# A change to a kernel

A Trainium2 kernel in raw Bass. Each change is traced through the code before it is run; then its result is given, and at the end why.

## The inputs

From the reference program:

~~~python
D_MODEL = 1024
BATCH = 1
SEQ = 1024
DEPTH = 1
DEC_BATCH = 1
DEC_SEQ = 512
PAST_LEN = 128
MIX_WIDTH = D_MODEL
HEAD_DIM = 64
D_FOURIER = MIX_WIDTH // 2
D_LRU = MIX_WIDTH - D_FOURIER
N_FOURIER_HEADS = D_FOURIER // HEAD_DIM
N_LRU_HEADS = D_LRU // HEAD_DIM
D_IN = D_FOURIER + 2 * D_LRU
CONV_WIDTH = 4
CONV_PAD_LEFT = 2
CONV_PAD_RIGHT = CONV_WIDTH - 1 - CONV_PAD_LEFT
LRU_C = 8.0
D_FF = 4 * D_MODEL
N_MOD = 6
EPS = 1e-6
kernel_name = "hybrid_fnet_rglru_adaln_encoder"
_drawn_inputs = setup_inputs
def setup_inputs(seed: int = 0) -> dict:
    key = jax.random.key(seed)
    ks = jax.random.split(key, 24)
    f32 = jnp.float32
    nrm = lambda k, shape, scale: (jax.random.normal(k, shape, f32) * scale).astype(f32)
    a0 = jax.random.uniform(ks[18], (DEPTH, 2, D_LRU), f32, 0.9, 0.999)
    return {
        "x_prompt": nrm(ks[0], (BATCH, SEQ, D_MODEL), 1.0),
        "x_sample": nrm(ks[1], (DEC_BATCH, DEC_SEQ, D_MODEL), 1.0),
        "c_prompt": nrm(ks[2], (BATCH, D_MODEL), 1.0),
        "c_sample": nrm(ks[3], (DEC_BATCH, D_MODEL), 1.0),
        "g_mix": 1.0 + nrm(ks[4], (DEPTH, D_MODEL), 0.02),
        "g_mlp": 1.0 + nrm(ks[5], (DEPTH, D_MODEL), 0.02),
        "w_mod": nrm(ks[6], (DEPTH, D_MODEL, N_MOD * D_MODEL), 0.5 * D_MODEL ** -0.5),
        "b_mod": nrm(ks[7], (DEPTH, N_MOD * D_MODEL), 0.02),
        "w_in": nrm(ks[8], (DEPTH, D_MODEL, D_IN), D_MODEL ** -0.5),
        "w_fourier": nrm(ks[9], (DEPTH, N_FOURIER_HEADS, HEAD_DIM, HEAD_DIM), HEAD_DIM ** -0.5),
        "conv_w": nrm(ks[10], (DEPTH, CONV_WIDTH, D_LRU), 0.5),
        "conv_b": nrm(ks[11], (DEPTH, D_LRU), 0.02),
        "w_rgate": nrm(ks[12], (DEPTH, 2, N_LRU_HEADS, HEAD_DIM, HEAD_DIM), HEAD_DIM ** -0.5),
        "b_rgate": nrm(ks[13], (DEPTH, 2, N_LRU_HEADS, HEAD_DIM), 0.02),
        "w_igate": nrm(ks[14], (DEPTH, 2, N_LRU_HEADS, HEAD_DIM, HEAD_DIM), HEAD_DIM ** -0.5),
        "b_igate": nrm(ks[15], (DEPTH, 2, N_LRU_HEADS, HEAD_DIM), 0.02),
        "lru_lambda": jnp.log(a0) - jnp.log1p(-a0),
        "w_out": nrm(ks[16], (DEPTH, MIX_WIDTH, D_MODEL), MIX_WIDTH ** -0.5),
        "w_ff1": nrm(ks[17], (DEPTH, D_MODEL, D_FF), D_MODEL ** -0.5),
        "w_ff2": nrm(ks[19], (DEPTH, D_FF, D_MODEL), D_FF ** -0.5),
        "g_final": 1.0 + nrm(ks[20], (D_MODEL,), 0.02),
    }
def setup_inputs(seed=0):
    import zlib
    import numpy as np
    out = dict(_drawn_inputs(seed))
    spreads = {}
    factors = {'g_mix': 8.0,
     'g_mlp': 18.057,
     'conv_b': 3.863,
     'b_rgate': 23.038,
     'b_igate': 8.0,
     'g_final': 8.049}
    for name, (base, spread) in spreads.items():
        noise = np.random.default_rng([zlib.crc32(name.encode()), seed]).standard_normal(out[name].shape)
        drawn = base * np.exp(spread * noise) if base else spread * noise
        out[name] = __import__('jax').numpy.asarray(drawn.astype(out[name].dtype))
    for name, factor in factors.items():
        out[name] = (out[name] * factor).astype(out[name].dtype)
    return out
~~~

## The kernel

This version passes the check below. Parts that the changes do not touch are left out, as marked.

~~~python
from contextlib import ExitStack
import numpy as np
import concourse.bass as bass
from concourse import mybir
F32 = mybir.dt.float32
F32R = mybir.dt.float32r
ALU = mybir.AluOpType
ACT = mybir.ActivationFunctionType
AX = mybir.AxisListType
P = 128
CH = 512
SEQS = (1024, 512)
OFFS = (0, 1024)
T = sum(SEQS)
NCH = T // CH
SEQ_OF = (0, 0, 1)
D = 1024
KD = D // P
DF = 512
FT = DF // P
HEAD = 64
DFF = 4096
FB = 256
NB = DFF // FB
JB = FB // P
EPS = 1e-6
LRU_C = 8.0
NMOD = 6
NTILE = 3 * FT
TILES = [FT + j // 2 if j % 2 == 0 else 2 * FT + j // 2 for j in range(2 * FT)] + list(range(FT))
PADL, PADR = 2, 1
UPAD = (0, PADL + SEQS[0] + PADR)
UPADW = UPAD[1] + PADL + SEQS[1] + PADR
V_C = 0
V_BMOD = V_C + 2 * KD
V_GMIX = V_BMOD + NMOD * KD
V_GMLP = V_GMIX + KD
V_GFIN = V_GMLP + KD
V_CONVW = V_GFIN + KD
V_CONVB = V_CONVW + 4 * FT
V_BR = V_CONVB + FT
V_BI = V_BR + 2 * FT
V_LAM = V_BI + 2 * FT
NV = V_LAM + 2 * FT
SHIFT1, SCALE1, GATE1, SHIFT2, SCALE2, GATE2 = range(NMOD)
def build_encoder(nc, vec_d, xT_d, w_mod_d, w_in_d, w_gate_d, w_four_d, w_out_d, w_ff1_d, w_ff2_d,
                  dft_head_d, dft_seq_d, yT_d):
    ctx = ExitStack()
    def sem(name):
        return ctx.enter_context(nc.semaphore(name))
    base = (nc.sbuf_base + 31) // 32 * 32
    at = {}
    def place(name, shape, dtype, offset):
        at[name] = offset
        return nc.alloc_sbuf_tensor_at(name, shape, dtype, offset=offset)
    cur = [base]
    def fixed(name, shape, dtype=F32):
        t = place(name, shape, dtype, cur[0])
        cur[0] += (4 * int(np.prod(shape[1:])) + 31) // 32 * 32
        return t
    vec = fixed("vec", [P, NV])
    ones = fixed("ones", [P, P])
    ident = fixed("ident", [P, P])
    dft_head = fixed("dft_head", [P, 2, P])
    c_sig = fixed("c_sig", [P, 2 * KD])
    c_silu = fixed("c_silu", [P, KD, 32])
    mod = fixed("mod", [P, NMOD, KD, 2])
    amp1 = fixed("amp1", [P, KD, 2])
    amp2 = fixed("amp2", [P, KD, 2])
    eps = fixed("eps", [P, 1])
    decay = fixed("decay", [P, 2, 2 * FT])
    sp = fixed("sp", [P, 6, 2 * FT])
# ... lines 73 to 77 left out
    A0 = cur[0]
    QT = 4 * T
    HALF = FT * QT
# ... lines 81 to 87 left out
    def hi(c, k):
        return (hi_f, hi_r)[k // FT][:, c, k % FT, :]
    def lo(c, k):
        return (lo_f, lo_r)[k // FT][:, c, k % FT, :]
# ... lines 92 to 101 left out
    s0 = W0 + HALF + (4 * UPADW + 31) // 32 * 32
    mod_raw = place("mod_raw", [P, 2, 2048], F32, s0)
# ... lines 104 to 106 left out
    mod_row = place("mod_row", [P, CH], F32, s0 + 16384)
    s1 = s0 + 16384 + 2048
    win_hi = [place(f"win_hi{i}", [P, KD, P], F32R, s1 + 8192 * i) for i in range(2)]
    win_lo = [place(f"win_lo{i}", [P, KD, P], F32R, s1 + 8192 * i + 4096) for i in range(2)]
# ... lines 111 to 115 left out
    wg_raw = place("wg_raw", [P, 4 * P], F32, s3 + 4096)
    assert s3 + 6144 <= nc.sbuf_usable_end
    sq8 = place("sq8", [P, KD, CH], F32, W0)
    sq8_other = place("sq8_other", [P, KD, CH], F32, A0 + 65536)
    diag_first = place("diag_first", [P, CH], F32, W0 + 16384)
    diag_last = place("diag_last", [P, CH], F32, W0 + 32768)
    mod_first = place("mod_first", [P, KD, 2048], F32, A0)
    wf_raw = place("wf_raw", [P, FT * P], F32, s3 + 4096)
    u_f = [place("u_f0", [P, T], F32, s0 + 10240), place("u_f1", [P, T], F32, W0 + HALF),
           place("u_f2", [P, T], F32, X0 + 6 * QT), place("u_f3", [P, T], F32, X0 + 7 * QT)]
    HT = T // 2
    HOFF = (0, SEQS[0] // 2)
# ... lines 128 to 139 left out
    WO_ORDER = (0, 1, 2, 4, 5, 3, 11, 6, 7, 12, 13, 14, 15, 8, 9, 10)
# ... lines 141 to 147 left out
    n_acc = place("n_acc", [P, CH], F32, s2 + 2048)
# ... lines 149 to 157 left out
    bank = [ctx.enter_context(nc.psum_tensor(f"bank{i}", [P, CH], F32)) for i in range(8)]
    GB, MB, NBK = (4, 5, 7), 6, 7
    ld_vec, ld_dft, ld_win, ld_wg, ld_wf, ld_tab, ld_w12 = map(
        sem, ("ld_vec", "ld_dft", "ld_win", "ld_wg", "ld_wf", "ld_tab", "ld_w12"))
    ld_x = [sem(f"ld_x{c}") for c in range(NCH)]
    ld_first = [sem(f"ld_first{k}") for k in range(KD)]
    ld_mod = [sem(f"ld_mod{i}") for i in range(2)]
    ld_wo = [sem(f"ld_wo{i}") for i in range(3)]
    st_y = [sem(f"st_y{i}") for i in range(4)]
# ... lines 167 to 174 left out
    sq_done = sem("sq_done")
    sq_added = sem("sq_added")
    sq_added_p = sem("sq_added_p")
    amp_set = sem("amp_set")
# ... lines 179 to 183 left out
    xn_done = sem("xn_done")
    h_done = sem("h_done")
    hhi_done = sem("hhi_done")
    hlo_done = sem("hlo_done")
    hlo_done_p = sem("hlo_done_p")
    mod_mm = sem("mod_mm")
    mod_rows = sem("mod_rows")
    mod_tr = sem("mod_tr")
    mod_cols = sem("mod_cols")
    win_hi_done, win_lo_done = sem("win_hi_done"), sem("win_lo_done")
    wg_hi_done, wg_lo_done = sem("wg_hi_done"), sem("wg_lo_done")
    in_mm = sem("in_mm")
# ... lines 196 to 228 left out
    y_done = sem("y_done")
    def after(eng, s, value):
        if not isinstance(value, int) or value > 0:
            eng.wait_ge(s, value)
    NLOAD = NCH * KD
    NN = NCH
    def shared(n):
        return n < NN or n >= 2 * NN
    def adds_v(n):
        return sum(3 if shared(m) else KD - 1 for m in range(n))
    def adds_p(n):
        return sum(3 if shared(m) else 0 for m in range(n))
    def squares(n):
        return sq8_other if n == 1 else sq8
    def norm_bank(n):
        return bank[(4, 5, 3)[n] if n < NN else NBK if n < 2 * NN else n - 2 * NN]
    def norm_diag(n):
        return diag_first if n < NN else n_acc if n < 2 * NN else diag_last
    def gates_after(j, c):
        f, r = divmod(NCH * j + c - (2 * NCH - 1), 2 * NCH)
        return (2 * f + r // 2, r % 2) if 0 <= f < FT and r < 4 else None
    def mod_steps_after(j):
        return range(KD + 2 * j, KD + 2 * j + 2) if j < KD else ()
    LRU_ALL = 2 * FT
    MIX_ORDER = (2, 3, 0, 1)
    MOD_AFTER = {(5, 0): 1, (9, 1): 2}
    AB_AFTER = 2 * FT + 1
    block = ctx.enter_context(nc.Block())
    @block.sync
    def _(sp):
        sp.dma_start(vec[:], vec_d).then_inc(ld_vec, 16)
        for c in range(NCH):
            sp.dma_start(x[:, c, :, :], xT_d[:, c * CH:(c + 1) * CH].rearrange("(k p) n -> p k n", p=P)
                         ).then_inc(ld_x[c], 16)
        sp.dma_start(win_raw[:], w_in_d[TILES[0]]).then_inc(ld_win, 16)
        sp.dma_start(dft_head[:], dft_head_d).then_inc(ld_dft, 16)
        for k in range(KD):
            sp.dma_start(mod_first[:, k, :], w_mod_d[k * P:(k + 1) * P, 0:2048]).then_inc(ld_first[k], 16)
        def load_mod(s):
            r, k = divmod(s, KD)
            if s >= KD + 2:
                sp.wait_ge(mod_mm, s - 1)
            sp.dma_start(mod_raw[:, s % 2, :], w_mod_d[k * P:(k + 1) * P, r * 2048:(r + 1) * 2048]
                         ).then_inc(ld_mod[s % 2], 16)
        sp.dma_start(wg_raw[:], w_gate_d[0]).then_inc(ld_wg, 16)
        for j in range(NTILE):
            if j + 1 < NTILE:
                sp.wait_ge(win_lo_done, j + 1)
                sp.dma_start(win_raw[:], w_in_d[TILES[j + 1]]).then_inc(ld_win, 16)
            for s in mod_steps_after(j):
# ... lines 279 to 288 left out
        def load_wo(i):
            if i < 3:
                sp.wait_ge(fold_lo_done, 3)
            else:
                sp.wait_ge(wo_lo_done, i - 2)
            half, d = divmod(WO_ORDER[i], KD)
            k0 = FT * (1 - half)
            sp.dma_start(wo_raw[i % 3][:], w_out_d[d, :, k0 * P:(k0 + FT) * P]).then_inc(ld_wo[i % 3], 16)
# ... lines 297 to 327 left out
    def _(pe):
        def three(out, w_hi, w_lo, v_hi, v_lo, first, last):
            pe.matmul(out, w_lo, v_hi, start=first, stop=False)
            pe.matmul(out, w_hi, v_lo, start=False, stop=False)
            return pe.matmul(out, w_hi, v_hi, start=False, stop=last)
        def norm_sum(n):
            pe.wait_ge(sq_added, adds_v(n + 1))
            if shared(n):
                pe.wait_ge(sq_added_p, adds_p(n + 1))
            if NN < n < 2 * NN:
                pe.wait_ge(xn_done, n * KD)
            parts = [squares(n)[:, 0, :], squares(n)[:, 4, :]] if shared(n) else [n_acc[:]]
            for b in range(4):
                for i, part in enumerate(parts):
                    m = pe.matmul(norm_bank(n)[:, b:b + 1], part[:, b * P:(b + 1) * P], ones[:, 0:1],
                                  start=(i == 0), stop=(i == len(parts) - 1))
            m.then_inc(norm_mm, 1)
        def norm_spread(n):
            pe.wait_ge(rstd_done, n + 1)
            pe.matmul(norm_bank(n)[:], ones[:], norm_diag(n)[:], start=True, stop=True).then_inc(norm_bc, 1)
        def mod_step(s):
            r, k = divmod(s, KD)
            if k == 0 and r > 0:
                pe.wait_ge(mod_rows, r)
            if r == 0:
                pe.wait_ge(ld_first[k], 16)
                w = mod_first[:, k, :]
            else:
                pe.wait_ge(ld_mod[s % 2], 16 * ((s - KD) // 2 + 1))
                w = mod_raw[:, s % 2, :]
            for q in range(4):
                m = pe.matmul(bank[MB][32 * q:32 * q + 32, :], c_silu[:, k, :],
                              w[:, q * CH:(q + 1) * CH], start=(k == 0), stop=(k == KD - 1),
                              skip_group_check=True)
            m.then_inc(mod_mm, 1)
        def mod_transpose(r):
            pe.wait_ge(mod_rows, r + 1)
            after(pe, gate_sig, (0, LRU_ALL // 2, LRU_ALL)[r] * 2 * NCH)
            for b in range(4):
                m = pe.transpose(bank[NBK][:, b * P:(b + 1) * P], mod_row[:, b * P:(b + 1) * P], ident[:])
            m.then_inc(mod_tr, 1)
        def in_tile(j, c):
            n = NCH * j + c
            if n >= 4:
                pe.wait_ge(in_evac, n - 3)
            elif n == 3:
                pe.wait_ge(xn_done, NLOAD)
            pe.wait_ge(win_lo_done, j + 1)
            for k in range(KD):
                if j == 0:
                    pe.wait_ge((hlo_done, hlo_done_p)[k % 2], c * KD // 2 + k // 2 + 1)
                m = three(bank[n % 4][:], win_hi[j % 2][:, k, :], win_lo[j % 2][:, k, :], hi(c, k), lo(c, k),
                          k == 0, k == KD - 1)
            m.then_inc(in_mm, 1)
        def gates(g, gate):
            f, d = divmod(g, 2)
            pe.wait_ge(wg_lo_done, f + 1)
            pe.wait_ge(conv_done, f + 1)
            if g == 0:
                pe.wait_ge(xn_done, NLOAD)
            pe.wait_ge(mod_cols, 1 if g < LRU_ALL // 2 else 2)
            for c in range(NCH):
                after(pe, gate_sig, (2 * g + gate - 1) * NCH + c + 1)
                cols = slice(c * CH, (c + 1) * CH)
                three(bank[GB[c]][:], wg_hi[:, 2 * d + gate, :], wg_lo[:, 2 * d + gate, :],
                      uc_hi[:, cols], uc_lo[:, cols], True, True).then_inc(gate_mm, 1)
        pe.wait_ge(const_set, 4)
        for n in range(NN - 1):
            norm_sum(n)
            norm_spread(n)
        pe.wait_ge(silu_c, 1)
        for s in range(KD):
            mod_step(s)
            if s == 3:
                norm_sum(NN - 1)
            elif s == 4:
                norm_spread(NN - 1)
        mod_transpose(0)
        for j in range(NTILE):
            for c in range(NCH):
                in_tile(j, c)
                if gates_after(j, c):
                    gates(*gates_after(j, c))
                if (j, c) in MOD_AFTER:
# ... lines 412 to 414 left out
            if j == AB_AFTER:
                pe.wait_ge(ld_dft, 16)
                pe.wait_ge(ld_wf, 16)
                pe.wait_ge(gate_sig, 2 * NCH * LRU_ALL)
                for t in range(2):
                    m = pe.matmul(bank[GB[t]][:], dft_head[:, t, :], wf_raw[:], start=True, stop=True)
                m.then_inc(ab_mm, 1)
        BP, BQ, BS, BE, BO, BT = 0, 1, 2, 3, 4, 5
        def pq(f):
            if f == 0:
                pe.wait_ge(in_evac, NCH * NTILE)
                pe.wait_ge(ab_set, 1)
                pe.wait_ge(mod_cols, 3)
            else:
                pe.wait_ge(pq_lo_done, 3 * f)
            pe.wait_ge(fold_lo_done, f + 1)
# ... lines 431 to 438 left out
        def edge_products():
            pe.wait_ge(edge_done, FT)
            for f in range(FT):
                m = pe.matmul(bank[NBK][:, 4 * f:4 * f + 4], a_f32[:, f, :], edge[:, f, :], start=True, stop=True)
            m.then_inc(edge_mm, 1)
# ... lines 444 to 471 left out
        def out_half(c, d, half, b, first, last):
            for kk in range(FT):
                k = FT * (1 - half) + kk
                q = half * KD + d
                m = three(bank[b][:], wo_hi[q][:, kk, :], wo_lo[q][:, kk, :], hi(c, k), lo(c, k),
                          first and kk == 0, last and kk == FT - 1)
            return m
# ... lines 479 to 545 left out
    def _(act):
# ... lines 547 to 567 left out
        def root(n):
            act.wait_ge(norm_mm, n + 1)
            after(act, rstd_done, n)
            act.activation(sd[:], norm_bank(n)[:, 0:4], ACT.Sqrt, bias=eps[:], scale=1.0 / D
                           ).then_inc(sd_done, 1)
        def split_win_hi(j):
            act.wait_ge(ld_win, 16 * (j + 1))
            if j >= 2:
                act.wait_ge(in_mm, NCH * (j - 1))
            act.activation(win_hi[j % 2][:].rearrange("p k m -> p (k m)"), win_raw[:], ACT.Copy
                           ).then_inc(win_hi_done, 1)
        def split_wg_hi(f):
            act.wait_ge(ld_wg, 16 * (f + 1))
            after(act, gate_mm, 4 * NCH * f)
            act.activation(wg_hi[:].rearrange("p g m -> p (g m)"), wg_raw[:], ACT.Copy).then_inc(wg_hi_done, 1)
        act.wait_ge(ld_vec, 16)
        act.activation(c_sig[:], vec[:, V_C:V_C + 2 * KD], ACT.Sigmoid).then_inc(sig_c, 1)
        act.wait_ge(lam_abs, 1)
        act.activation(sp[:, 1, :], sp[:, 0, :], ACT.Exp, scale=-1.0).then_inc(lam_exp, 1)
# ... lines 587 to 591 left out
                    root(n - 1)
        root(NN - 1)
        split_win_hi(0)
        def mod_copy(r):
            act.wait_ge(mod_mm, KD * (r + 1))
            if r > 0:
                act.wait_ge(mod_tr, r)
            act.activation(mod_row[:], bank[MB][:], ACT.Copy).then_inc(mod_rows, 1)
        mod_copy(0)
        act.wait_ge(mod_cols, 1)
        act.wait_ge(amp_set, 1)
        for c in range(NCH):
            s = SEQ_OF[c]
            for k in range(KD):
                act.wait_ge(xn_done, c * KD + k + 1)
                act.activation(x[:, c, k, :], x[:, c, k, :], ACT.Identity, bias=mod[:, SHIFT1, k, s:s + 1],
                               scale=amp1[:, k, s:s + 1]).then_inc(h_done, 1)
            if c == 1:
                split_win_hi(1)
        act.wait_ge(hlo_done, NLOAD // 2)
        act.wait_ge(hlo_done_p, NLOAD // 2)
        split_wg_hi(0)
        def evac_in(j):
            for c in range(NCH):
                n = NCH * j + c
                act.wait_ge(in_mm, n + 1)
                src = bank[n % 4][:]
                cols = slice(c * CH, (c + 1) * CH)
                if j < 2 * FT and j % 2 == 0:
                    s = SEQ_OF[c]
                    after(act, conv_done, j // 2)
                    o = UPAD[s] + PADL + c * CH - OFFS[s]
                    act.activation(u_pad[:, o:o + CH], src, ACT.Copy).then_inc(in_evac, 1)
                elif j < 2 * FT:
                    act.activation(yr[:, j // 2, cols], src, ACT.Gelu_apprx_tanh).then_inc(in_evac, 1)
                else:
                    f = j - 2 * FT
                    if f == 0:
                        act.wait_ge(mod_mm, 3 * KD)
                    if f == 1:
                        act.wait_ge(conv_done, FT)
                    if f > 1:
                        act.wait_ge(gate_mm, 2 * NCH * LRU_ALL)
                    act.activation(u_f[f][:, cols], src, ACT.Copy).then_inc(in_evac, 1)
                if c == 1 and 0 < j < NTILE - 1:
                    split_win_hi(j + 1)
# ... lines 638 to 646 left out
                elif n >= 2 * NCH and gates_after(*divmod(n - 1, NCH)):
                    lru_sqrt(gates_after(*divmod(n - 1, NCH))[0])
                if (j, c) in ((4, 0), (8, 0)):
                    mod_copy(j // 4)
        def gate_sigmoids(g, gate):
            f, d = divmod(g, 2)
            dst, col = ((rr, V_BR), (ii, V_BI))[gate]
            after(act, (lru_m2, lru_scan)[gate], g)
            for c in range(NCH):
                act.wait_ge(gate_mm, (2 * g + gate) * NCH + c + 1)
                b = vec[:, col + d * FT + f:col + d * FT + f + 1]
                act.activation(dst[:, c * CH:(c + 1) * CH], bank[GB[c]][:], ACT.Sigmoid, bias=b
                               ).then_inc(gate_sig, 1)
        def lru_coefficients(g):
            f, d = divmod(g, 2)
            act.wait_ge(gate_sig, (2 * g + 1) * NCH)
            act.wait_ge(decay_set, 1)
            w = d * FT + f
            act.activation(aa[:], rr[:], ACT.Exp, scale=decay[:, 0, w:w + 1]).then_inc(lru_a, 1)
            act.wait_ge(lru_a, g + 1)
            act.activation(rr[:], rr[:], ACT.Tanh, scale=decay[:, 1, w:w + 1]).then_inc(lru_t, 1)
            after(act, lru_done, f)
            act.activation(qq[:], aa[:], ACT.Square).then_inc(lru_q, 1)
        def lru_sqrt(g):
            act.wait_ge(lru_m2, g + 1)
            act.activation(qq[:], qq[:], ACT.Sqrt).then_inc(lru_m, 1)
        def fold_split_hi(f):
            act.wait_ge(fold_done, f + 1)
            if f > 1:
                act.wait_ge(pq_mm, 2 * (f - 1))
            elif f == 1:
                act.wait_ge(in_mm, NCH * NTILE)
            else:
                act.wait_ge(lru_done, FT)
            act.activation(fold_hi[f % 2][:].rearrange("p t n -> p (t n)"),
                           fold[f][:].rearrange("p t n -> p (t n)"), ACT.Copy).then_inc(fold_hi_done, 1)
# ... lines 683 to 706 left out
        def pq_split_hi(f):
            b = f % 2
            if f == 0:
                act.wait_ge(in_mm, NCH * NTILE)
            elif f == 1:
                act.wait_ge(mixr_lo, FT * NCH // 2)
            else:
                act.wait_ge(eo_mm, 2 * (f - 1))
            act.wait_ge(pq_mm, 2 * f + 2)
            for i in range(3):
                act.activation(pq_hi[b][:, i, :], bank[i][:], ACT.Copy,
                               scale=SEQS[0 if i < 2 else 1] ** -0.5).then_inc(pq_hi_done, 1)
# ... lines 719 to 731 left out
        def copy_e(f):
            act.wait_ge(bias_done, 1)
            for s in range(2):
                act.wait_ge(eo_mm, 2 * f + s + 1)
                after(act, eo_done, 3 * (f - 1) + 1 + 2 * s)
                src = bank[3][:] if s == 0 else bank[5][:, 0:256]
                h = SEQS[s] // 2
                for sign in range(2):
                    act.activation(e_sb[s][:, sign:h:2], src[:, sign::2], ACT.Identity,
                                   bias=bias_e[:, f, s, sign:sign + 1]).then_inc(e_done, 1)
# ... lines 742 to 744 left out
        def table_hi(rows):
            for i in rows:
                act.activation(tab_hi[:, i // 4, i % 4, :], tab_raw[:, i, :], ACT.Copy).then_inc(tab_hi_done, 1)
# ... lines 748 to 770 left out
        def modulate(n):
            c = n % NN
            s = SEQ_OF[c]
            for k in range(KD):
                m = n * KD + k
                act.wait_ge(xn_done, m + 1)
                act.activation(hi(c, k), n_t[k % 2][:], ACT.Identity, bias=mod[:, SHIFT2, k, s:s + 1]
                               ).then_inc(hhi_done, 1)
# ... lines 779 to 802 left out
        def hidden(b, c):
            for j in range(JB):
                i = JB * c + j
                n = JB * NCH * b + i
                act.wait_ge(ff1_mm, n + 1)
                after(act, hid_lo_done, n - 1)
                act.activation(tmp[j][:], bank[i % 3][:], ACT.Relu).then_inc(ff1_relu, 1)
                act.wait_ge(ff1_relu, n + 1)
                act.activation(tmp[j][:], tmp[j][:], ACT.Square).then_inc(ff1_sq, 1)
                act.wait_ge(ff1_sq, n + 1)
                act.activation(hid_hi[:, c, j, :], tmp[j][:], ACT.Copy).then_inc(hid_hi_done, 1)
        def mlp_block(b, first=False, last=False):
            hidden(b, 0)
            if first:
                modulate(2 * NN - 1)
            split_w(b, 1)
            hidden(b, 1)
            hidden(b, 2)
            if not last:
                split_w(b + 1, 0)
# ... lines 823 to 831 left out
    def _(dve):
        own = [0]
        def chain(ins):
            own[0] += 1
            ins.then_inc(dve_own, 1)
            dve.wait_ge(dve_own, own[0])
        def add_square(n, k):
            i = adds_v(n) + (k - 5 if shared(n) else k - 1)
            acc, sq = (squares(n)[:, 4, :], squares(n)[:, k, :]) if shared(n) else (n_acc[:], n_sq[k % 2][:])
            after(dve, sq_added, i)
            dve.wait_ge(sq_done, n * KD + k + 1)
            dve.tensor_tensor(acc, acc, sq, ALU.add).then_inc(sq_added, 1)
        def rstd(n):
            dve.wait_ge(sd_done, n + 1)
            chain(dve.reciprocal(rc[:], sd[:]))
            after(dve, norm_bc, n)
            for b in range(4):
                m = dve.tensor_scalar(norm_diag(n)[:, b * P:(b + 1) * P], ident[:], rc[:, b:b + 1], None, ALU.mult)
            m.then_inc(rstd_done, 1)
        def amplitude(dst, g, scale):
            for s in range(2):
                m = dve.scalar_tensor_tensor(dst[:, :, s], mod[:, scale, :, s], 1.0, vec[:, g:g + KD], ALU.add,
                                             ALU.mult)
            m.then_inc(amp_set, 1)
        def mod_columns(r):
            dve.wait_ge(mod_tr, r + 1)
            src = bank[NBK][:].rearrange("p (b i h s) -> p i h b s", b=4, i=2, h=2)
            bm = vec[:, V_BMOD + 2 * r * KD:V_BMOD + 2 * (r + 1) * KD].rearrange("p (i h b) -> p i h b", i=2, h=2)
            dst = mod[:, 2 * r:2 * r + 2, :, :].rearrange("p i (h b) s -> p i h b s", h=2)
            for s in range(2):
                for i in range(2):
                    m = dve.tensor_tensor(dst[:, i, :, :, s], src[:, i, :, :, s], bm[:, i], ALU.add)
            m.then_inc(mod_cols, 1)
            dve.wait_ge(mod_cols, r + 1)
        dve.wait_ge(ld_vec, 16)
        dve.wait_ge(const_set, 4)
        lam = vec[:, V_LAM:V_LAM + 2 * FT]
        chain(dve.tensor_scalar(sp[:, 2, :], lam, -1.0, None, ALU.mult))
        chain(dve.tensor_tensor(sp[:, 0, :], lam, sp[:, 2, :], ALU.max))
        dve.sem_inc(lam_abs, 1)
# ... lines 872 to 887 left out
        dve.tensor_scalar(decay[:, 0, :], sp[:, 5, :], -LRU_C, None, ALU.mult)
        dve.tensor_scalar(decay[:, 1, :], sp[:, 5, :], LRU_C, None, ALU.mult).then_inc(decay_set, 1)
        def x_rstd(n):
            dve.wait_ge(norm_bc, n + 1)
            for k in range(KD):
                dve.tensor_tensor(x[:, n, k, :], x[:, n, k, :], norm_bank(n)[:], ALU.mult).then_inc(xn_done, 1)
        for n in range(NN):
            for k in range(5, KD):
                add_square(n, k)
            rstd(n)
            if n > 0:
                x_rstd(n - 1)
        x_rstd(NN - 1)
        mod_columns(0)
        amplitude(amp1, V_GMIX, SCALE1)
        dve.wait_ge(mod_mm, KD)
        for c in range(NCH):
            for k in range(0, KD, 2):
                for i in (k, k + 1):
                    dve.wait_ge(h_done, c * KD + i + 1)
                    dve.tensor_copy(hi(c, i), x[:, c, i, :]).then_inc(hhi_done, 1)
                dve.wait_ge(hhi_done, c * KD + k + 1)
                dve.tensor_tensor(lo(c, k), x[:, c, k, :], hi(c, k), ALU.subtract).then_inc(hlo_done, 1)
        def conv(f):
            dve.wait_ge(in_evac, NCH * (2 * f + 1))
            after(dve, lru_ix, 2 * f)
            after(dve, gate_mm, 4 * NCH * f)
            w = [vec[:, V_CONVW + t * FT + f:V_CONVW + t * FT + f + 1] for t in range(4)]
            b = vec[:, V_CONVB + f:V_CONVB + f + 1]
            for t in range(4):
                for s in range(2):
                    src = u_pad[:, UPAD[s] + t:UPAD[s] + t + SEQS[s]]
                    dst = uc[:, OFFS[s]:OFFS[s] + SEQS[s]]
                    if t == 0:
                        m = dve.tensor_scalar(dst, src, w[0], b, ALU.mult, ALU.add)
                    else:
                        m = dve.scalar_tensor_tensor(dst, src, w[t], dst, ALU.mult, ALU.add)
                chain(m)
        def conv_split():
            chain(dve.tensor_copy(uc_hi[:], uc[:]))
            dve.tensor_tensor(uc_lo[:], uc[:], uc_hi[:], ALU.subtract).then_inc(conv_done, 1)
        def lru_input(g):
            dve.wait_ge(gate_sig, 2 * NCH * (g + 1))
            dve.tensor_tensor(ii[:], ii[:], uc[:], ALU.mult).then_inc(lru_ix, 1)
        def lru_root(g):
            dve.wait_ge(lru_q, g + 1)
            chain(dve.scalar_tensor_tensor(qq[:], qq[:], 1.0, rr[:], ALU.add, ALU.mult))
            dve.tensor_scalar(qq[:], qq[:], 0.0, None, ALU.max).then_inc(lru_m2, 1)
# ... lines 936 to 972 left out
        def edges(f):
            dve.wait_ge(in_evac, NCH * (2 * FT + f + 1))
            for s in range(2):
                u = u_f[f][:, OFFS[s]:OFFS[s] + SEQS[s]]
                dve.tensor_copy(edge[:, f, 2 * s:2 * s + 1], u[:, SEQS[s] // 2:SEQS[s] // 2 + 1])
                m = dve.tensor_reduce(alt[:, s, :], u.rearrange("p (n t) -> p t n", t=2), AX.X, ALU.add)
            chain(m)
            for s in range(2):
                m = dve.tensor_tensor(edge[:, f, 2 * s + 1:2 * s + 2], alt[:, s, 0:1], alt[:, s, 1:2], ALU.subtract)
            m.then_inc(edge_done, 1)
            dve.wait_ge(edge_done, f + 1)
# ... lines 984 to 1000 left out
        def fold_split_lo(f):
            dve.wait_ge(fold_hi_done, f + 1)
            dve.tensor_tensor(fold_lo[f % 2][:].rearrange("p t n -> p (t n)"),
                              fold[f][:].rearrange("p t n -> p (t n)"),
                              fold_hi[f % 2][:].rearrange("p t n -> p (t n)"), ALU.subtract).then_inc(fold_lo_done, 1)
        def mix_split_hi(tiles):
            for f in tiles:
                for c in range(NCH):
                    dve.tensor_copy(hi_r[:, c, f, :], yr[:, f, c * CH:(c + 1) * CH]).then_inc(mixr_hi, 1)
        def pq_split_lo(f):
            b = f % 2
            for i in range(3):
                dve.wait_ge(pq_hi_done, 3 * f + i + 1)
                dve.scalar_tensor_tensor(pq_lo[b][:, i, :], bank[i][:], SEQS[0 if i < 2 else 1] ** -0.5,
                                         pq_hi[b][:, i, :], ALU.mult, ALU.subtract).then_inc(pq_lo_done, 1)
# ... lines 1016 to 1040 left out
        def table_lo(rows):
            for i in rows:
                dve.wait_ge(tab_hi_done, i + 1)
                dve.tensor_tensor(tab_lo[:, i // 4, i % 4, :], tab_raw[:, i, :], tab_hi[:, i // 4, i % 4, :],
                                  ALU.subtract).then_inc(tab_lo_done, 1)
# ... lines 1046 to 1093 left out
        def hidden_lo(b, c):
            for j in range(JB):
                n = JB * NCH * b + JB * c + j
                dve.wait_ge(hid_hi_done, n + 1)
                dve.tensor_tensor(hid_lo[:, c, j, :], tmp[j][:], hid_hi[:, c, j, :], ALU.subtract
                                  ).then_inc(hid_lo_done, 1)
        def mlp_block(b, first=False, last=False):
# ... lines 1101 to 1105 left out
            for c in range(NCH):
                s = SEQ_OF[c]
                for d in range(KD):
                    n = KD * c + d
                    dve.wait_ge(ff2_mm, NCH * KD * b + n + 1)
                    dve.scalar_tensor_tensor(x[:, c, d, :], bank[3 + n % 4][:], mod[:, GATE2, d, s:s + 1],
                                             x[:, c, d, :], ALU.mult, ALU.add).then_inc(ff2_evac, 1)
                    if last:
                        if d > 5:
                            add_square(2 * NN + c, d - 1)
                        if c > 0 and d == 1:
                            rstd(2 * NN + c - 1)
                        if c > 0:
                            final(c - 1, {2: (0,), 3: (1, 2), 4: (3, 4), 5: (5, 6), 6: (7,)}.get(d, ()))
                if last:
                    add_square(2 * NN + c, KD - 1)
        def final(c, tiles):
            for k in tiles:
                dve.wait_ge(norm_bc, 2 * NN + c + 1)
                dve.scalar_tensor_tensor(x[:, c, k, :], x[:, c, k, :], vec[:, V_GFIN + k:V_GFIN + k + 1],
                                         norm_bank(2 * NN + c)[:], ALU.mult, ALU.mult).then_inc(y_done, 1)
        mlp_block(0, first=True)
        with dve.Fori(1, NB - 1) as b:
# ... lines 1129 to 1133 left out
    def _(pool):
# ... lines 1135 to 1145 left out
        def split_win_lo(j):
            pool.wait_ge(win_hi_done, j + 1)
            pool.tensor_tensor(win_lo[j % 2][:].rearrange("p k m -> p (k m)"), win_raw[:],
                               win_hi[j % 2][:].rearrange("p k m -> p (k m)"), ALU.subtract
                               ).then_inc(win_lo_done, 1)
        def add_squares(n):
            for k in range(1, 4):
                i = adds_p(n) + k - 1
                after(pool, sq_added_p, i)
                pool.wait_ge(sq_done, n * KD + k + 1)
                pool.tensor_tensor(squares(n)[:, 0, :], squares(n)[:, 0, :], squares(n)[:, k, :], ALU.add).then_inc(sq_added_p, 1)
        for n in range(NN):
            add_squares(n)
        split_win_lo(0)
        for c in range(NCH):
            for k in range(1, KD, 2):
                pool.wait_ge(hhi_done, c * KD + k + 1)
                pool.tensor_tensor(lo(c, k), x[:, c, k, :], hi(c, k), ALU.subtract).then_inc(hlo_done_p, 1)
            if c == 1:
                split_win_lo(1)
        def split_wg_lo(f):
            pool.wait_ge(wg_hi_done, f + 1)
            pool.tensor_tensor(wg_lo[:].rearrange("p g m -> p (g m)"), wg_raw[:],
                               wg_hi[:].rearrange("p g m -> p (g m)"), ALU.subtract).then_inc(wg_lo_done, 1)
# ... lines 1170 to 1175 left out
        for i, (f, c) in enumerate((f, c) for f in MIX_ORDER for c in range(NCH)):
            pool.wait_ge(mixr_hi, i + 1)
            pool.tensor_tensor(lo_r[:, c, f, :], yr[:, f, c * CH:(c + 1) * CH], hi_r[:, c, f, :],
                               ALU.subtract).then_inc(mixr_lo, 1)
# ... lines 1180 to 1183 left out
        def split_w(b, which):
            dst, src, hi_done, done = ((w1_lo, w1_hi, w1_hi_done, w1_lo_done),
                                       (w2_lo, w2_hi, w2_hi_done, w2_lo_done))[which]
            dst = dst[:].rearrange("p a m -> p (a m)")
            src = src[:].rearrange("p a m -> p (a m)")
            for i in range(4):
                cols = slice(i * CH, (i + 1) * CH)
                pool.wait_ge(hi_done, 4 * b + i + 1)
                m = pool.tensor_tensor(dst[:, cols], w12_raw[:, cols], src[:, cols], ALU.subtract)
            m.then_inc(done, 1)
# ... lines 1194 to 1201 left out
def kernel(**inputs):
# ... lines 1203 to 1205 left out
    def columns(v):
        return np.ascontiguousarray(np.asarray(v).reshape(-1, P).T)
    vec = np.concatenate([columns(v) for v in (
        a["c_prompt"], a["c_sample"], a["b_mod"], a["g_mix"], a["g_mlp"], a["g_final"], a["conv_w"],
        a["conv_b"], a["b_rgate"], a["b_igate"], a["lru_lambda"])], axis=1)
    def block_diagonal(w):
        lead = w.shape[:-3]
        out = np.zeros(lead + (w.shape[-3] // 2, P, P), w.dtype)
        out[..., :HEAD, :HEAD] = w[..., 0::2, :, :]
        out[..., HEAD:, HEAD:] = w[..., 1::2, :, :]
        return out
# ... lines 1217 to 1233 left out
    for name, v in (("vec", vec), ("xT", xT), ("w_mod", a["w_mod"][0]), ("w_in", w_in), ("w_gate", w_gate),
# ... lines 1235 to 1238 left out
        args[f"{name}_d"] = nc.dram_tensor(f"in_{name}", v.shape, mybir.dt.from_np(v.dtype),
                                           kind="ExternalInput").ap()
    args["yT_d"] = nc.dram_tensor("out_yT", (D, T), F32, kind="ExternalOutput").ap()
# ... lines 1242 to 1246 left out
~~~

## The check

Each version is built for the chip and then run in the instruction-level simulator with its race detector on. The run must end, and the outputs must be finite and agree with the reference within bounds. A version can fail by a data race, a semaphore race, a deadlock, NaN or inf, wrong values, a read of memory that it has not written, or a refusal by the build. The simulator fills memory that was never written with NaN and refuses most reads of bytes that still belong to an earlier tile. The race detector takes semaphore waits and drains, with what follows from them, as order. Queue order serves between TensorE's matmuls and transposes, except in the row-tile case below; on another engine it does not order a compute instruction's write after an earlier compute instruction's read, whatever the distance. It also counts as data races, when nothing orders them, two engines on one PSUM bank and 32-partition quadrant, reads included; two matmuls from different row tiles of one tiling mode into one bank and quadrant; and two Pool instructions in which different Q7 cores both read or both write the same 16 partitions, the cores being counted from each operand's start partition. A wait on an engine's compute instruction covers its earlier compute instructions. Most reads of SBUF or PSUM bytes last written under another tensor's name are refused, padding included.

## Change 1, to the kernel above

~~~diff
--- before.py
+++ after.py
@@ -63,6 +63,7 @@
     ident = fixed("ident", [P, P])
     dft_head = fixed("dft_head", [P, 2, P])
     c_sig = fixed("c_sig", [P, 2 * KD])
+    pick = fixed("pick", [P, 2])
     c_silu = fixed("c_silu", [P, KD, 32])
     mod = fixed("mod", [P, NMOD, KD, 2])
     amp1 = fixed("amp1", [P, KD, 2])
@@ -116,10 +117,13 @@
     wg_raw = place("wg_raw", [P, 4 * P], F32, s3 + 4096)
     assert s3 + 6144 <= nc.sbuf_usable_end
     sq8 = place("sq8", [P, KD, CH], F32, W0)
-    sq8_other = place("sq8_other", [P, KD, CH], F32, A0 + 65536)
+    sq8_other = place("sq8_other", [P, KD, CH], F32, A0 + 16384)
     diag_first = place("diag_first", [P, CH], F32, W0 + 16384)
     diag_last = place("diag_last", [P, CH], F32, W0 + 32768)
-    mod_first = place("mod_first", [P, KD, 2048], F32, A0)
+    NQ = 4
+    QF = D // NQ
+    mod_first = [place(f"mod_first{q}", [P, 2, KD, QF], F32, o)
+                 for q, o in enumerate((A0, A0 + 2 * HALF, A0 + 2 * HALF + 16384, s0))]
     wf_raw = place("wf_raw", [P, FT * P], F32, s3 + 4096)
     u_f = [place("u_f0", [P, T], F32, s0 + 10240), place("u_f1", [P, T], F32, W0 + HALF),
            place("u_f2", [P, T], F32, X0 + 6 * QT), place("u_f3", [P, T], F32, X0 + 7 * QT)]
@@ -160,7 +164,7 @@
     ld_vec, ld_dft, ld_win, ld_wg, ld_wf, ld_tab, ld_w12 = map(
         sem, ("ld_vec", "ld_dft", "ld_win", "ld_wg", "ld_wf", "ld_tab", "ld_w12"))
     ld_x = [sem(f"ld_x{c}") for c in range(NCH)]
-    ld_first = [sem(f"ld_first{k}") for k in range(KD)]
+    ld_first = [[sem(f"ld_first{q}_{i}") for i in range(2)] for q in range(NQ)]
     ld_mod = [sem(f"ld_mod{i}") for i in range(2)]
     ld_wo = [sem(f"ld_wo{i}") for i in range(3)]
     st_y = [sem(f"st_y{i}") for i in range(4)]
@@ -234,8 +238,10 @@
     NN = NCH
     def shared(n):
         return n < NN or n >= 2 * NN
+    def add_order(n):
+        return (5, 6, 7, 0) if n < NN else (5, 6, 0, 7) if n >= 2 * NN else tuple(range(1, KD))
     def adds_v(n):
-        return sum(3 if shared(m) else KD - 1 for m in range(n))
+        return sum(len(add_order(m)) for m in range(n))
     def adds_p(n):
         return sum(3 if shared(m) else 0 for m in range(n))
     def squares(n):
@@ -251,6 +257,8 @@
         return range(KD + 2 * j, KD + 2 * j + 2) if j < KD else ()
     LRU_ALL = 2 * FT
     MIX_ORDER = (2, 3, 0, 1)
+    def mod_count(s):
+        return NQ + s - KD + 1
     MOD_AFTER = {(5, 0): 1, (9, 1): 2}
     AB_AFTER = 2 * FT + 1
     block = ctx.enter_context(nc.Block())
@@ -262,12 +270,14 @@
                          ).then_inc(ld_x[c], 16)
         sp.dma_start(win_raw[:], w_in_d[TILES[0]]).then_inc(ld_win, 16)
         sp.dma_start(dft_head[:], dft_head_d).then_inc(ld_dft, 16)
-        for k in range(KD):
-            sp.dma_start(mod_first[:, k, :], w_mod_d[k * P:(k + 1) * P, 0:2048]).then_inc(ld_first[k], 16)
+        for q in range(NQ):
+            for i in range(2):
+                cols = slice(i * D + q * QF, i * D + (q + 1) * QF)
+                sp.dma_start(mod_first[q][:, i, :, :], w_mod_d[:, cols].rearrange("(k p) n -> p k n", p=P)
+                             ).then_inc(ld_first[q][i], 16)
         def load_mod(s):
             r, k = divmod(s, KD)
-            if s >= KD + 2:
-                sp.wait_ge(mod_mm, s - 1)
+            sp.wait_ge(mod_mm, mod_count(max(s - 2, KD - 1)))
             sp.dma_start(mod_raw[:, s % 2, :], w_mod_d[k * P:(k + 1) * P, r * 2048:(r + 1) * 2048]
                          ).then_inc(ld_mod[s % 2], 16)
         sp.dma_start(wg_raw[:], w_gate_d[0]).then_inc(ld_wg, 16)
@@ -332,15 +342,12 @@
             return pe.matmul(out, w_hi, v_hi, start=False, stop=last)
         def norm_sum(n):
             pe.wait_ge(sq_added, adds_v(n + 1))
-            if shared(n):
-                pe.wait_ge(sq_added_p, adds_p(n + 1))
             if NN < n < 2 * NN:
                 pe.wait_ge(xn_done, n * KD)
-            parts = [squares(n)[:, 0, :], squares(n)[:, 4, :]] if shared(n) else [n_acc[:]]
+            total = squares(n)[:, 4, :] if shared(n) else n_acc[:]
             for b in range(4):
-                for i, part in enumerate(parts):
-                    m = pe.matmul(norm_bank(n)[:, b:b + 1], part[:, b * P:(b + 1) * P], ones[:, 0:1],
-                                  start=(i == 0), stop=(i == len(parts) - 1))
+                m = pe.matmul(norm_bank(n)[:, b:b + 1], total[:, b * P:(b + 1) * P], ones[:, 0:1],
+                              start=True, stop=True)
             m.then_inc(norm_mm, 1)
         def norm_spread(n):
             pe.wait_ge(rstd_done, n + 1)
@@ -348,20 +355,40 @@
         def mod_step(s):
             r, k = divmod(s, KD)
             if k == 0 and r > 0:
-                pe.wait_ge(mod_rows, r)
-            if r == 0:
-                pe.wait_ge(ld_first[k], 16)
-                w = mod_first[:, k, :]
-            else:
-                pe.wait_ge(ld_mod[s % 2], 16 * ((s - KD) // 2 + 1))
-                w = mod_raw[:, s % 2, :]
+                pe.wait_ge(mod_rows, NQ + r - 1)
+            pe.wait_ge(ld_mod[s % 2], 16 * ((s - KD) // 2 + 1))
             for q in range(4):
                 m = pe.matmul(bank[MB][32 * q:32 * q + 32, :], c_silu[:, k, :],
-                              w[:, q * CH:(q + 1) * CH], start=(k == 0), stop=(k == KD - 1),
+                              mod_raw[:, s % 2, q * CH:(q + 1) * CH], start=(k == 0), stop=(k == KD - 1),
                               skip_group_check=True)
             m.then_inc(mod_mm, 1)
+        def mod_quarter(q):
+            after(pe, mod_rows, q)
+            for i in range(2):
+                pe.wait_ge(ld_first[q][i], 16)
+            for k in range(KD):
+                g = 32 * (k % 4)
+                m = pe.matmul(bank[MB][g:g + 32, :], c_silu[:, k, :], mod_first[q][:, :, k, :],
+                              start=(k < 4), stop=(k >= 4), skip_group_check=True)
+            m.then_inc(mod_mm, 1)
+        def mod_quarter_sum(q):
+            pe.wait_ge(mod_rows, q + 1)
+            after(pe, mod_cols, q)
+            for b in range(4):
+                m = pe.matmul(bank[NBK][:, 2 * b:2 * b + 2], mod_row[:, b * P:(b + 1) * P], pick[:],
+                              start=True, stop=True)
+            m.then_inc(mod_tr, 1)
+        def first_tile(q):
+            pe.wait_ge(win_lo_done, 1)
+            for c in range(NCH):
+                for k in (2 * q, 2 * q + 1):
+                    pe.wait_ge((hlo_done, hlo_done_p)[k % 2], q * NCH + c + 1)
+                    m = three(bank[c][:], win_hi[0][:, k, :], win_lo[0][:, k, :], hi(c, k), lo(c, k),
+                              k == 0, k == KD - 1)
+                if q == NQ - 1:
+                    m.then_inc(in_mm, 1)
         def mod_transpose(r):
-            pe.wait_ge(mod_rows, r + 1)
+            pe.wait_ge(mod_rows, NQ + r)
             after(pe, gate_sig, (0, LRU_ALL // 2, LRU_ALL)[r] * 2 * NCH)
             for b in range(4):
                 m = pe.transpose(bank[NBK][:, b * P:(b + 1) * P], mod_row[:, b * P:(b + 1) * P], ident[:])
@@ -374,8 +401,6 @@
                 pe.wait_ge(xn_done, NLOAD)
             pe.wait_ge(win_lo_done, j + 1)
             for k in range(KD):
-                if j == 0:
-                    pe.wait_ge((hlo_done, hlo_done_p)[k % 2], c * KD // 2 + k // 2 + 1)
                 m = three(bank[n % 4][:], win_hi[j % 2][:, k, :], win_lo[j % 2][:, k, :], hi(c, k), lo(c, k),
                           k == 0, k == KD - 1)
             m.then_inc(in_mm, 1)
@@ -385,27 +410,27 @@
             pe.wait_ge(conv_done, f + 1)
             if g == 0:
                 pe.wait_ge(xn_done, NLOAD)
-            pe.wait_ge(mod_cols, 1 if g < LRU_ALL // 2 else 2)
+            pe.wait_ge(mod_cols, NQ if g < LRU_ALL // 2 else NQ + 1)
             for c in range(NCH):
                 after(pe, gate_sig, (2 * g + gate - 1) * NCH + c + 1)
                 cols = slice(c * CH, (c + 1) * CH)
                 three(bank[GB[c]][:], wg_hi[:, 2 * d + gate, :], wg_lo[:, 2 * d + gate, :],
                       uc_hi[:, cols], uc_lo[:, cols], True, True).then_inc(gate_mm, 1)
         pe.wait_ge(const_set, 4)
-        for n in range(NN - 1):
+        for n in range(NN):
             norm_sum(n)
             norm_spread(n)
         pe.wait_ge(silu_c, 1)
-        for s in range(KD):
-            mod_step(s)
-            if s == 3:
-                norm_sum(NN - 1)
-            elif s == 4:
-                norm_spread(NN - 1)
-        mod_transpose(0)
+        for q in range(NQ):
+            mod_quarter(q)
+            mod_quarter_sum(q)
+            if q > 0:
+                first_tile(q - 1)
+        first_tile(NQ - 1)
         for j in range(NTILE):
             for c in range(NCH):
-                in_tile(j, c)
+                if j > 0:
+                    in_tile(j, c)
                 if gates_after(j, c):
                     gates(*gates_after(j, c))
                 if (j, c) in MOD_AFTER:
@@ -424,7 +449,7 @@
             if f == 0:
                 pe.wait_ge(in_evac, NCH * NTILE)
                 pe.wait_ge(ab_set, 1)
-                pe.wait_ge(mod_cols, 3)
+                pe.wait_ge(mod_cols, NQ + 2)
             else:
                 pe.wait_ge(pq_lo_done, 3 * f)
             pe.wait_ge(fold_lo_done, f + 1)
@@ -592,22 +617,24 @@
                     root(n - 1)
         root(NN - 1)
         split_win_hi(0)
-        def mod_copy(r):
-            act.wait_ge(mod_mm, KD * (r + 1))
-            if r > 0:
-                act.wait_ge(mod_tr, r)
+        def mod_copy(n):
+            act.wait_ge(mod_mm, n + 1 if n < NQ else mod_count((n - NQ + 2) * KD - 1))
+            after(act, mod_tr, n)
             act.activation(mod_row[:], bank[MB][:], ACT.Copy).then_inc(mod_rows, 1)
-        mod_copy(0)
-        act.wait_ge(mod_cols, 1)
-        act.wait_ge(amp_set, 1)
-        for c in range(NCH):
-            s = SEQ_OF[c]
-            for k in range(KD):
-                act.wait_ge(xn_done, c * KD + k + 1)
+        def modulate_first(q):
+            act.wait_ge(mod_cols, q + 1)
+            act.wait_ge(amp_set, q + 1)
+            for c, k in ((c, k) for c in range(NCH) for k in (2 * q, 2 * q + 1)):
+                s = SEQ_OF[c]
+                act.wait_ge(xn_done, (c + 1) * KD)
                 act.activation(x[:, c, k, :], x[:, c, k, :], ACT.Identity, bias=mod[:, SHIFT1, k, s:s + 1],
                                scale=amp1[:, k, s:s + 1]).then_inc(h_done, 1)
-            if c == 1:
-                split_win_hi(1)
+        for q in range(NQ):
+            mod_copy(q)
+            if q > 0:
+                modulate_first(q - 1)
+        split_win_hi(1)
+        modulate_first(NQ - 1)
         act.wait_ge(hlo_done, NLOAD // 2)
         act.wait_ge(hlo_done_p, NLOAD // 2)
         split_wg_hi(0)
@@ -647,7 +674,7 @@
                 elif n >= 2 * NCH and gates_after(*divmod(n - 1, NCH)):
                     lru_sqrt(gates_after(*divmod(n - 1, NCH))[0])
                 if (j, c) in ((4, 0), (8, 0)):
-                    mod_copy(j // 4)
+                    mod_copy(NQ + j // 4 - 1)
         def gate_sigmoids(g, gate):
             f, d = divmod(g, 2)
             dst, col = ((rr, V_BR), (ii, V_BI))[gate]
@@ -836,10 +863,13 @@
             ins.then_inc(dve_own, 1)
             dve.wait_ge(dve_own, own[0])
         def add_square(n, k):
-            i = adds_v(n) + (k - 5 if shared(n) else k - 1)
+            i = adds_v(n) + add_order(n).index(k)
+            if k == 0:
+                dve.wait_ge(sq_added_p, adds_p(n + 1))
             acc, sq = (squares(n)[:, 4, :], squares(n)[:, k, :]) if shared(n) else (n_acc[:], n_sq[k % 2][:])
             after(dve, sq_added, i)
-            dve.wait_ge(sq_done, n * KD + k + 1)
+            if k > 0:
+                dve.wait_ge(sq_done, n * KD + k + 1)
             dve.tensor_tensor(acc, acc, sq, ALU.add).then_inc(sq_added, 1)
         def rstd(n):
             dve.wait_ge(sd_done, n + 1)
@@ -854,7 +884,7 @@
                                              ALU.mult)
             m.then_inc(amp_set, 1)
         def mod_columns(r):
-            dve.wait_ge(mod_tr, r + 1)
+            dve.wait_ge(mod_tr, NQ + r)
             src = bank[NBK][:].rearrange("p (b i h s) -> p i h b s", b=4, i=2, h=2)
             bm = vec[:, V_BMOD + 2 * r * KD:V_BMOD + 2 * (r + 1) * KD].rearrange("p (i h b) -> p i h b", i=2, h=2)
             dst = mod[:, 2 * r:2 * r + 2, :, :].rearrange("p i (h b) s -> p i h b s", h=2)
@@ -862,9 +892,10 @@
                 for i in range(2):
                     m = dve.tensor_tensor(dst[:, i, :, :, s], src[:, i, :, :, s], bm[:, i], ALU.add)
             m.then_inc(mod_cols, 1)
-            dve.wait_ge(mod_cols, r + 1)
+            dve.wait_ge(mod_cols, NQ + r)
         dve.wait_ge(ld_vec, 16)
         dve.wait_ge(const_set, 4)
+        dve.tensor_reduce(pick[:], ident[:].rearrange("p (g r) -> p r g", g=4)[:, 0:2, :], AX.X, ALU.add)
         lam = vec[:, V_LAM:V_LAM + 2 * FT]
         chain(dve.tensor_scalar(sp[:, 2, :], lam, -1.0, None, ALU.mult))
         chain(dve.tensor_tensor(sp[:, 0, :], lam, sp[:, 2, :], ALU.max))
@@ -892,22 +923,39 @@
             for k in range(KD):
                 dve.tensor_tensor(x[:, n, k, :], x[:, n, k, :], norm_bank(n)[:], ALU.mult).then_inc(xn_done, 1)
         for n in range(NN):
-            for k in range(5, KD):
+            for k in add_order(n):
                 add_square(n, k)
             rstd(n)
             if n > 0:
                 x_rstd(n - 1)
         x_rstd(NN - 1)
-        mod_columns(0)
-        amplitude(amp1, V_GMIX, SCALE1)
-        dve.wait_ge(mod_mm, KD)
-        for c in range(NCH):
-            for k in range(0, KD, 2):
-                for i in (k, k + 1):
-                    dve.wait_ge(h_done, c * KD + i + 1)
-                    dve.tensor_copy(hi(c, i), x[:, c, i, :]).then_inc(hhi_done, 1)
-                dve.wait_ge(hhi_done, c * KD + k + 1)
+        def mod_quarter_columns(q):
+            dve.wait_ge(mod_tr, q + 1)
+            tiles = slice(2 * q, 2 * q + 2)
+            src = bank[NBK][:, 0:8].rearrange("p (i k s) -> p i k s", i=2, k=2)
+            bm = vec[:, V_BMOD:V_BMOD + 2 * KD].rearrange("p (i k) -> p i k", i=2)
+            for s in range(2):
+                m = dve.tensor_tensor(mod[:, 0:2, tiles, s], src[:, :, :, s], bm[:, :, tiles], ALU.add)
+            m.then_inc(mod_cols, 1)
+            dve.wait_ge(mod_cols, q + 1)
+            for s in range(2):
+                m = dve.scalar_tensor_tensor(amp1[:, tiles, s], mod[:, SCALE1, tiles, s], 1.0,
+                                             vec[:, V_GMIX + 2 * q:V_GMIX + 2 * q + 2], ALU.add, ALU.mult)
+            m.then_inc(amp_set, 1)
+        def first_split(q):
+            for c in range(NCH):
+                k = 2 * q
+                m = (q * NCH + c) * 2
+                for i in range(2):
+                    dve.wait_ge(h_done, m + i + 1)
+                    dve.tensor_copy(hi(c, k + i), x[:, c, k + i, :]).then_inc(hhi_done, 1)
+                dve.wait_ge(hhi_done, m + 1)
                 dve.tensor_tensor(lo(c, k), x[:, c, k, :], hi(c, k), ALU.subtract).then_inc(hlo_done, 1)
+        for q in range(NQ):
+            mod_quarter_columns(q)
+            if q > 0:
+                first_split(q - 1)
+        first_split(NQ - 1)
         def conv(f):
             dve.wait_ge(in_evac, NCH * (2 * f + 1))
             after(dve, lru_ix, 2 * f)
@@ -1113,6 +1161,8 @@
                     if last:
                         if d > 5:
                             add_square(2 * NN + c, d - 1)
+                        if d == KD - 1:
+                            add_square(2 * NN + c, 0)
                         if c > 0 and d == 1:
                             rstd(2 * NN + c - 1)
                         if c > 0:
@@ -1157,12 +1207,13 @@
         for n in range(NN):
             add_squares(n)
         split_win_lo(0)
-        for c in range(NCH):
-            for k in range(1, KD, 2):
-                pool.wait_ge(hhi_done, c * KD + k + 1)
+        for q in range(NQ):
+            if q == NQ - 1:
+                split_win_lo(1)
+            for c in range(NCH):
+                k = 2 * q + 1
+                pool.wait_ge(hhi_done, (q * NCH + c) * 2 + 2)
                 pool.tensor_tensor(lo(c, k), x[:, c, k, :], hi(c, k), ALU.subtract).then_inc(hlo_done_p, 1)
-            if c == 1:
-                split_win_lo(1)
         def split_wg_lo(f):
             pool.wait_ge(wg_hi_done, f + 1)
             pool.tensor_tensor(wg_lo[:].rearrange("p g m -> p (g m)"), wg_raw[:],
~~~

### Trace

1. The hunks in order.
 - `pick` [P,2] is added to the fixed area, so later addresses move by 32 bytes.
 - `sq8_other` moves to A0+16384. `mod_first` becomes four tiles of 16384 bytes at A0, A0+2*HALF, A0+2*HALF+16384 and s0.
 - `ld_first` becomes 4x2 semaphores.
 - `add_order` and `mod_count` are new, and `adds_v` follows `add_order`.
 - SP: quarter loads; `load_mod` always waits on `mod_mm`.
 - PE: `norm_sum` uses one part. `mod_step` is for r > 0 only. `mod_quarter`, `mod_quarter_sum` and `first_tile` are new (banks 6, 7 and 0 to 2). Waits on `mod_rows` and `mod_cols` are re-based.
 - ACT: `mod_copy(n)` is re-counted; `modulate_first(q)` is new.
 - DVE: `add_square` takes k = 0; `pick`, `mod_quarter_columns` and `first_split` are new; the `mod_mm` wait of KD goes.
 - Pool: low halves go by quarter, and `split_win_lo(1)` moves.

2. `pick` and its values. `dve.tensor_reduce(pick[:], ident...)` follows `dve.wait_ge(const_set, 4)`. With g=4 and r=32, column r of `pick` has ones at partitions r, 32+r, 64+r and 96+r for r = 0, 1. The view is [P,2,4] and the result is [P,2], so the shapes agree. PE first uses it in `mod_quarter_sum(0)`, after `norm_sum` waits `sq_added`, whose increments come from later DVE instructions. A wait on a compute instruction covers the engine's earlier compute instructions, so that read is ordered.

3. Quarter products. Is the accumulation sound? `g = 32 * (k % 4)`: k = 0..3 start quadrants 0 to 3 of bank 6, and k = 4..7 add to them. The Trainium skill (PSUM page) states that `first_mm` clears one bank in the quadrants written, so these four groups do not clear each other. Each contracts all 128 rows, so they differ by column tile only. The moving operand is 2x256 = 512 columns, one bank. `pick` then adds the four quadrants, and b = 2*i + kk matches `"p (i k s)"` over 8 columns. The four matmuls with `start=True` into bank 7 clear bits only and nothing accumulates afterwards. The values are right.

4. The quarter hand-offs. For q = 0, `mod_mm` reaches 1, `mod_copy(0)` waits 1, `mod_rows` becomes 1, the sum waits 1, `mod_tr` becomes 1, and the columns wait 1. For q = 1, PE waits `mod_rows` 1 before rewriting bank 6, ACT waits `mod_tr` 1 before rewriting `mod_row`, and PE waits `mod_cols` 1 before rewriting bank 7. For q = 3 these are 3, 3 and 3. No cycle appears: `first_tile(q-1)` follows `mod_quarter_sum(q)`, and ACT's `modulate_first(q-1)` follows `mod_copy(q)`.

5. Buffers. `mod_first[0]` ends at A0+16384, where `sq8_other` begins; that ends at A0+32768, below A0+49152. DVE writes hi of quarter q-1 after `mod_tr` q+1, so the reads by `mod_quarter(0..q)` are complete. Whether the low half of quarter 0 lies in A0+49152..A0+81920 while `mod_first[2]` is still to be read depends on lines 81 to 87, which are left out; it stays open. `mod_first[3]` shares s0 with `mod_raw`; `load_mod(8)` waits `mod_count(7)` = 4, that is all four quarters, and `load_mod(10)` waits `mod_count(8)` = 5, the step that last read its slot.

6. Squares. For n = 0 the order (5,6,7,0) gives indices 0 to 3 and `adds_v(1)` = 4. The add of slot 0 waits `sq_added_p` 3. In the last norms the calls are 5 at d=6, then 6 and 0 at d=7, then 7 after the loop, which matches (5,6,0,7). These agree.

7. `first_tile`. The split counter for (q, c) is q*3+c+1, up to 12, matching the DVE and Pool loop orders. `hhi_done` for the odd tile is (q*3+c)*2+2, up to 24. Banks 0, 1 and 2 each keep one open group, started at k = 0 and stopped at k = 7, with `in_mm` raised at q = 3. The evacuation `bank[n % 4]` for n = 0..2 agrees.

8. The total of `mod_mm`. Which waits remain on it, and can each be met? `mod_quarter` raises it once per q: 4. `mod_step` raises it once per step, and `mod_steps_after(j)` yields steps 8 to 23 over j = 0..7: 16. The total is 4 + 16 = 20, where it was 3 * KD = 24 before. The re-based waits fit: `mod_copy(4)` asks `mod_count(15)` = 12, `mod_copy(5)` asks `mod_count(23)` = 20, and `load_mod(23)` asks `mod_count(21)` = 18.

9. One wait lies in `evac_in`, between hunks, and keeps its old form: `if f == 0: act.wait_ge(mod_mm, 3 * KD)`. It is met at j = 2*FT = 8, c = 0, and needs 24. Could `mod_mm` still rise to 24? `mod_step` for r = 0 would wait on `ld_mod` for a count of zero or less, and the printed first phase no longer calls it. The call sites in lines 412 to 414 are left out, but the steps loaded by SP are only 8 to 23, and `mod_copy(5)` is built around 20 as the total. So the semaphore stops at 20.

10. The consequence. ACT blocks before evacuating tile 8, chunk 0 (n = 24). `mod_copy(5)` at (8, 0), after this evacuation, is not issued, and `in_evac` stays at 24. PE's `in_tile` for n = 28 waits `in_evac` 25 and stops. Pool and DVE then run out of inputs. No other engine can supply the missing four increments.

11. Remaining re-based counts. `mod_transpose(1)` waits `mod_rows` 5 and `mod_transpose(2)` waits 6; gates wait `mod_cols` 4 or 5, and `pq(0)` waits 6. These agree with `mod_columns`. `amp_set` now reaches 4 after the first norm; any wait on it in the left-out part of `norm_apply` cannot be checked.

12. Weighing. The certain fault is the unreduced 24 against a `mod_mm` total of 20, met on every schedule at the ninth projection tile. The possible overlap in step 5 would come earlier, but it rests on an unseen placement that the chosen offsets appear to respect. The forecast is that the run hangs with ACT waiting on `mod_mm`.

Verdict before the run: it deadlocks (chance of passing: 3 in 100).

### Result

The version deadlocked.

~~~text
DeadlockException: Deadlock detected!
simulate(): machine quiescent with 39 timeline(s) still parked — deadlock:
  core 0 I-1439: parked on SemWait { wait: SyncWait { sync_type: semaphore, id: 161, ant_name: Some("gate_sig"), wait_mode: sem_ge_imm, wait_value: Some(40), wait_reg: None }, receive_overhead_ns: 29 }
  core 0 I-250: parked on SemWait { wait: SyncWait { sync_type: semaphore, id: 154, ant_name: Some("win_lo_done"), wait_mode: sem_ge_imm, wait_value: Some(10), wait_reg: None }, receive_overhead_ns: 0 }
  core 0 I-4155: parked on SemWait { wait: SyncWait { sync_type: semaphore, id: 149, ant_name: Some("mod_mm"), wait_mode: sem_ge_imm, wait_value: Some(24), wait_reg: None }, receive_overhead_ns: 8 }
[cut]
~~~

## Trying a fix

Step 9 found it: the message's `mod_mm` 24 is ACT's `3 * KD` wait in `evac_in`, against 20 increments. `gate_sig` 40 is PE in `gates(7, 0)`, `win_lo_done` 10 is SP, both behind ACT. The wait needs the last step's count, `mod_count(3 * KD - 1)`. The message is cut.

~~~diff
--- before.py
+++ after.py
@@ -655,5 +655,5 @@
                     f = j - 2 * FT
                     if f == 0:
-                        act.wait_ge(mod_mm, 3 * KD)
+                        act.wait_ge(mod_mm, mod_count(3 * KD - 1))
                     if f == 1:
                         act.wait_ge(conv_done, FT)
~~~

`mod_count(23)` is 4 + 23 - 8 + 1 = 20, the last increment, so ACT passes and `u_f0` is still written only after every product has read `mod_raw`, whose bytes it shares. The other printed waits on `mod_mm`, `mod_rows`, `mod_tr` and `mod_cols` are already re-based. The remaining risk is a left-out wait on `amp_set` with its old count, or an overlap in the unseen placements of `mod_first`; both seem less likely than a clean run. Chance of passing: 79 in 100.

The patched version passed the check.

The run confirms that 20 is reachable, that nothing else in the change blocks or corrupts the run in the simulator, and that the left-out placements and `amp_set` waits raised as risks did no harm there; the patched version was not run on a chip. The patch cures the fault. It gives up no part of the change and adds no order beyond what writing `u_f0` over `mod_raw` needs. No other printed wait on `mod_mm` keeps an old total.

## Why change 1 failed

The rule, from the code and the message: a wait cannot pass a value that is never posted. Before the change `mod_step` ran for steps 0 to 23 and raised `mod_mm` once each, so `3 * KD` was exactly the total, and the wait in `evac_in` guarded the bytes of `mod_raw` without blocking. A chip would hang too: the Trainium skill's page on debugging hangs lists unsatisfiable semaphore waits as a cause (not run).

The trace in hindsight. The forecast was right, by the true cause. Steps 8 and 9 decided it, and their numbers hold when recounted. One sentence of step 10 is false: PE does not get as far as n = 28 and its wait for `in_evac` 25. In the printed code `gate_sig` 40 is asked only by `gates(7, 0)` at c = 0, which follows n = 25, so PE parks there. Even past that point, n = 27 (j = 9) would first need `win_lo_done` 10, which never comes. The forecast of a hang is not affected. Step 5's doubt about low halves over `mod_first[2]` rested on left-out lines 81 to 87; the patched version keeps that placement, and its pass settles the doubt for the simulator only. Step 11's doubt about left-out waits on `amp_set` is settled likewise. Step 8 leaned on unprinted call sites in lines 412 to 414; the parked wait and the pass with 20 agree with its total.

To carry over. When a change alters how many times a semaphore is raised, recount its new total and search every engine for waits on it, including those between the hunks that still carry the old constant.
